# A change to a kernel

A Trainium2 kernel in raw Bass. Each change is traced through the code before it is run; then its result is given, and at the end why.

## The inputs

From the reference program:

~~~python
D_MODEL = 1024
BATCH = 1
SEQ = 256
DEPTH = 2
DEC_BATCH = 8
DEC_SEQ = 1
PAST_LEN = 256
PAGE_SIZE = 128
N_HEADS = 16
HEAD_DIM = D_MODEL // N_HEADS
MOBA_BLOCK = 256
MOBA_TOPK = 3
QUERY_CHUNK = 64
CONV_WIDTH = 31
D_FF = 2816
N_EXPERTS = 8
MOE_TOPK = 2
D_FF_EXPERT = 3584
EXPERT_GROUP = 128
N_ATTN_LAYERS = (DEPTH + 1) // 2
N_CONV_LAYERS = DEPTH // 2
LN_EPS = 1e-5
DEEPNORM_ALPHA = (2 * DEPTH) ** 0.25
DEEPNORM_BETA = (8 * DEPTH) ** -0.25
kernel_name = 'moba_conformer_moe_decoder_step'
~~~

The reference program's inputs, by name, type and shape:

~~~text
x_prompt: float32 [1, 256, 1024]
x_sample: float32 [8, 1, 1024]
cache_k: float32 [1, 20, 128, 16, 64]
cache_v: float32 [1, 20, 128, 16, 64]
state_conv: float32 [1, 8, 30, 1024]
page_table: int32 [8, 2]
c_prompt: float32 [1, 1024]
c_sample: float32 [8, 1024]
ada_w: float32 [2, 1024, 6144]
ada_b: float32 [2, 6144]
ln_g: float32 [2, 2, 1024]
ln_b: float32 [2, 2, 1024]
attn_w_qkv: float32 [1, 1024, 3072]
attn_w_o: float32 [1, 1024, 1024]
conv_w_pw1: float32 [1, 1024, 2048]
conv_b_pw1: float32 [1, 2048]
conv_w_dw: float32 [1, 31, 1024]
conv_b_dw: float32 [1, 1024]
conv_ln_g: float32 [1, 1024]
conv_ln_b: float32 [1, 1024]
conv_w_pw2: float32 [1, 1024, 1024]
conv_b_pw2: float32 [1, 1024]
ffn_w1: float32 [1, 1024, 2816]
ffn_w3: float32 [1, 1024, 2816]
ffn_w2: float32 [1, 2816, 1024]
moe_w_router: float32 [1, 1024, 8]
moe_b_router: float32 [1, 8]
moe_w1: float32 [1, 8, 1024, 3584]
moe_w3: float32 [1, 8, 1024, 3584]
moe_w2: float32 [1, 8, 3584, 1024]
~~~

## The kernel

This version passes the check below. Parts that the changes do not touch are left out, as marked.

~~~python
from contextlib import ExitStack
import concourse.bass as bass
from concourse import mybir
F32 = mybir.dt.float32
F32R = mybir.dt.float32r
I32 = mybir.dt.int32
U32 = mybir.dt.uint32
ALU = mybir.AluOpType
ACT = mybir.ActivationFunctionType
AX = mybir.AxisListType
P = 128
D = 1024
KC = D // P
TP = 256
NS = 8
T = TP + NS
TILES = ((0, 128), (128, 128), (256, NS))
H, HD = 16, 64
PAST = 256
PAGES = PAST // P
# ... lines 21 to 35 left out
RING = 7
SLOTW = 2048
# ... lines 38 to 65 left out
def build(nc, x_prompt, x_sample, cache_k, cache_v, state_conv, page_table, c_prompt, c_sample,
# ... lines 67 to 71 left out
    with ctx:
# ... lines 73 to 75 left out
        def ev(name):
            if name not in sems:
                sems[name] = ctx.enter_context(nc.semaphore(name))
            return sems[name]
        ring = sb("ring", [P, RING, SLOTW])
        xT = sb("xT", [P, KC, T])
        hT = sb("hT", [P, KC, T])
        h_hi = sb("h_hi", [P, KC, T], F32R)
        h_lo = sb("h_lo", [P, KC, T], F32R)
# ... lines 85 to 90 left out
        prm = sb("prm", [P, 512])
        adaT = sb("adaT", [P, 2, 48, 9])
        ident = sb("ident", [P, P])
        ones = sb("ones", [P, P])
        mean_w = sb("mean_w", [P, P])
        before = sb("before", [P, P])
# ... lines 97 to 104 left out
        t8 = sb("t8", [P, KC, NS])
# ... lines 106 to 109 left out
        pages_sb = sb("pages_sb", [1, NS * PAGES], I32)
        arow_sb = sb("arow_sb", [P, 2, 512])
        cT_sb = sb("cT_sb", [P, KC * 32])
        cT = cT_sb[:, :].rearrange("p (c n) -> p c n", n=32)
# ... lines 114 to 118 left out
        def carve(start):
            at = [start]
            def take(n, parts=P):
                a = at[0]
                at[0] += n
                assert at[0] <= arena_end, at[0]
                return arena[0:parts, a:a + n]
# ... lines 126 to 128 left out
        A = carve(0)
# ... lines 130 to 133 left out
        kx_tok = kx.rearrange("p (i n) -> p i n", i=2)
        kx_s = A(D)
# ... lines 136 to 142 left out
        e16 = A(16)
        e8 = A(NS)
        e8T = rstd[0:NS, 0:P]
        slope8 = A(H)
        slope8_c = A(1)
        st_p = A(16)
        ss = A(H, NS)
        t16 = A(H)
# ... lines 151 to 154 left out
        rows = arena[:, r_off:r_off + 512].rearrange("p (i n) -> p i n", i=4)
# ... lines 156 to 231 left out
        y_rows = [ring[:, i, 0:D] for i in range(3)]
        moe.close()
        stream = []
        w_qkv, w_o = attn_w_qkv[0], attn_w_o[0]
        def block(name, w, c0, k0=0, kn=KC, split=True):
            src = w[k0 * P:(k0 + kn) * P, c0:c0 + 256].rearrange("(k p) n -> p k n", p=P)
# ... lines 238 to 256 stand in the diff
        PAGES_AT = ((0, 1), (2, 3), (4,), (5,), (6,), (7,), (), ())
        for c in range(KC):
            if c + 2 < KC:
                qkv_block(KV[c + 2])
            else:
# ... lines 262 to 290 left out
        index = {s[0]: n for n, s in enumerate(stream)}
# ... lines 292 to 294 left out
        split_no = {name: q for q, name in enumerate(splits)}
        used = {}
        freed = {}
        for n, (_n, loads, _who) in enumerate(stream):
            per_pos[n % RING] += 16 * len(loads)
            loaded.append(per_pos[n % RING])
        slot_sem = [ev(f"slot{i}_loaded") for i in range(RING)]
# ... lines 302 to 305 left out
        def slot_of(name, w=256):
            return ring[:, index[name] % RING, :].rearrange("p (k n) -> p k n", n=w)
        def wait_slot(eng, name):
            n = index[name]
            eng.wait_ge(slot_sem[n % RING], loaded[n])
        psum_filled, psum_drained = ev("psum_filled"), ev("psum_drained")
        order = []
# ... lines 313 to 341 left out
        class Steps:
            def __init__(self, eng, sem):
                self.eng, self.sem, self.n, self.open = eng, sem, {}, {}
            def __call__(self, ins, sem=None, by=1):
                sem = self.sem if sem is None else sem
# ... lines 347 to 350 left out
            def add(self, sem, by):
                self.settle()
                self.eng.sem_inc(sem, by)
                self.n[id(sem)] = self.n.get(id(sem), 0) + by
            def reach(self, behind):
                self.eng.wait_ge(self.sem, self.n[id(self.sem)] - behind)
            def settle(self):
                for key, sem in self.open.items():
                    self.eng.wait_ge(sem, self.n[key])
                self.open = {}
            def announce(self, name):
                self.settle()
                self.eng.sem_inc(ev(name), 1)
        @block_.tensor
        def _(pe):
            def group(name):
                n = len(order)
                if n >= NBANK:
                    pe.wait_ge(psum_drained, n - NBANK + 1)
                order.append(name)
                where[name] = n
                return banks[:, n % NBANK, :]
            def filled(ins):
                ins.then_inc(psum_filled, 1)
            def slot_done(name):
                used[index[name]] = (psum_filled, len(order))
            def halves(name, k, m):
                i = (split_no[name] * UNITS + k // 4) % SPLITS
                cols = slice((k % 4) * 256 + m * P, (k % 4) * 256 + (m + 1) * P)
                return w_hi[:, i, cols], w_lo[:, i, cols]
            def wait_split(name):
                pe.wait_ge(ev("w_lo_ready"), UNITS * (split_no[name] + 1))
            def dense(slots, x_hi, x_lo, behind=None):
                for s in slots:
                    wait_split(s)
                    for m in range(2):
                        bk = group((s, m))
                        for k in range(KC):
                            hi, lo = halves(s, k, m)
                            for i, (w, x) in enumerate(((hi, x_hi), (hi, x_lo), (lo, x_hi))):
                                mm = pe.matmul(bk[:, 0:T], w, x[:, k, :], start=(k == 0 and i == 0),
                                               stop=(k == KC - 1 and i == 2))
                        filled(mm)
# ... lines 394 to 410 stand in the diff
                layer, j = pending.pop(0)
                i = layer * 12 + j
                pe.wait_ge(ev("ada_row_kept"), i + 1)
                bk = group(("adaT", layer, j))
                for m in range(4):
                    mm = pe.matmul(bk[:, 9 * m:9 * m + 9], arow[i % 4][:, m * P:(m + 1) * P], fold, start=True, stop=True)
                filled(mm)
            def filler():
                layer, j = todo.pop(0)
# ... lines 420 to 433 left out
            def mean_behind(i, z):
                def behind(s, m):
                    n = behind.n
                    behind.n += 1
                    if n >= 2:
                        mean_chunk(i, z, n - 2)
                behind.n = 0
                return behind
            def norm(i, z, s, rest=(KC - 2, KC - 1), beside=()):
# ... lines 443 to 446 left out
                for part in range(PARTS):
                    pe.wait_ge(ev("ln_squares_ready"), PARTS * i + part + 1)
                    for c in range(KC)[part * KC // PARTS:(part + 1) * KC // PARTS]:
                        mm = pe.matmul(stat2[:, 0:T], mean_w[:, :], s[:, c, :], start=(c == 0), stop=(c == KC - 1))
                mm.then_inc(ev("stats_filled"), 1)
# ... lines 452 to 463 stand in the diff
                mm = pe.transpose(bk[:, 9 * k:9 * k + 9], c_rows[:, k * P:(k + 1) * P], ident[0:9, 0:9])
            filled(mm)
            pe.wait_ge(ev("x_loaded"), 16 * 2)
            for k in range(KC):
                bk = group(("xT", k))
                for i, (t0, tn) in enumerate(TILES):
# ... lines 470 to 483 stand in the diff
            turn("q_s", lambda c: qkT[:, c, TP:T], NS, 2)
            def turn_pair(name, src, g):
                bk = group((name, g))
                for i in range(2):
                    for c in range(2):
                        mm = pe.transpose(bk[:, (2 * i + c) * P:(2 * i + c + 1) * P], src[:, 2 * g + c, i * P:(i + 1) * P], ident[:, :])
                filled(mm)
# ... lines 491 to 564 left out
            for e in range(2):
# ... lines 566 to 577 left out
                for n in range(e, NS, 2):
                    used[index[("V", n)]] = (ev("even_values_used"), 1) if e == 0 else (ev("values_used"), 2)
                if e == 0:
                    attend(KC - 1)
            pe.wait_ge(ev("own_pv_ready"), 1)
            bk = group("attn_s")
            for c in range(KC):
                mm = pe.matmul(bk[:, c * NS:(c + 1) * NS], own_pv[:, c * P:(c + 1) * P], e8, start=True, stop=True)
            filled(mm)
# ... lines 587 to 593 stand in the diff
                    while pending:
                        ada_turn()
            behind = mean_behind(1, zT)
            for cb in range(4):
                two = [group(("f2", cb, m)) for m in range(2)]
                for kb in range(3):
# ... lines 600 to 603 left out
                    for m in range(2):
                        for k in range(min(KC, FM - kb * KC)):
                            hi, lo = halves(name, k, m)
# ... lines 607 to 610 left out
                        if kb == 2:
                            filled(mm)
                    if kb < 2:
                        mm.then_inc(ev("f2_blocks_used"), 1)
                        freed[split_no[name]] = (ev("f2_blocks_used"), 2 * cb + kb + 1)
                    else:
                        freed[split_no[name]] = (psum_filled, len(order))
# ... lines 618 to 624 stand in the diff
                for i in range(PE_TAPS):
                    pe.wait_ge(ev("diag_ready"), c * PE_TAPS + i + 1)
                    j = CW - PE_TAPS + i
                    mm = pe.matmul(bk[:, 0:TP], dw_diag[:, (c * PE_TAPS + i) % DIAGS, :], up[:, c, j:j + TP],
                                   start=(i == 0), stop=(i == PE_TAPS - 1))
                    if i < PE_TAPS - 1:
                        mm.then_inc(ev("diag_used"), 1)
                filled(mm)
# ... lines 633 to 651 left out
            turn("u_p", lambda c: up[:, c, TP:TP + CW - 1], CW - 1, 2)
            turn("u_s", lambda c: us[:, c, :, CW - 1], NS, 2)
            norm(2, ydw, sq, beside=beside_norm[2])
            pe.wait_ge(ev("conv_ready"), 2)
            behind = mean_behind(3, zT)
            dense([("p2", 0)], h_hi, h_lo, behind)
            while pending:
# ... lines 659 to 665 stand in the diff
                pe.matmul(bk[0:tn, 8 * i:8 * i + 8], ones[0:1, 0:tn], br[:, :], start=True, stop=False)
                for k in range(KC):
                    mm = pe.matmul(bk[0:tn, 8 * i:8 * i + 8], hT[:, k, t0:t0 + tn], wr[:, k, :], start=False, stop=(k == KC - 1))
            filled(mm)
            for i, (t0, tn) in enumerate(TILES):
                turn(("h_tok", i), lambda c: hT[:, c, t0:t0 + tn], tn, 2)
            pe.wait_ge(ev("selected_ready"), 1)
            bk = group("ranks")
# ... lines 674 to 680 left out
            pe.wait_ge(psum_drained, len(order))
            pe.sem_inc(ev("moe_units_used"), WBUF)
# ... lines 683 to 695 left out
            def rows_large(d):
                at, _room = row_places(d)
                pe.wait_ge(ev("large_sel_ready"), 1 if d is None else d + 1)
# ... lines 699 to 704 left out
            def cols_large(d):
                at, room = row_places(d)
                for n in range(2):
                    pe.wait_ge(ev("large_rows_kept"), (0 if d is None else 2 * d) + n + 1)
# ... lines 709 to 733 left out
            def turn_large(w, p):
# ... lines 735 to 741 left out
                if CHUNKS[p][1] == 1:
                    pe.sem_inc(ev("moe_gT_filled"), 1)
            def unit(w, n, x_passes, g_passes):
# ... lines 745 to 747 left out
                hi, lo = w_unit(n)
                if kind == "w2":
# ... lines 750 to 752 left out
                    for t in (2 * part, 2 * part + 1):
                        for b in range(2):
                            c = slice((t % 2) * 1024 + b * 512, (t % 2) * 1024 + (b + 1) * 512)
                            for i, (g, y) in enumerate(g_passes(p, t, hi[:, c], lo[:, c])):
                                mm = pe.matmul(out_b[:, b, :], g, y, start=(p == 0 and t == 0 and i == 0),
                                               stop=(p == NCH - 1 and t == 2 * last + 1 and i == len(g_passes(p, t, hi, lo)) - 1),
                                               skip_group_check=True)
                else:
                    bk = h1_b if kind == "w1" else h3_b
                    width = 512 * wide
# ... lines 763 to 782 left out
            def small(w, first=False):
                for n in range(ES):
                    if n == 0:
                        pe.wait_ge(ev("small_x_ready"), w + 1)
                    if n in (8, 20, 32):
                        pe.wait_ge(ev("moe_h1_kept"), NCH * w + 1 + (8, 20, 32).index(n))
                    if n in (12, 24, 34):
                        pe.wait_ge(ev("moe_h3_kept"), NCH * w + 1 + (12, 24, 34).index(n))
# ... lines 791 to 813 left out
            def large(d, w):
                for n in range(ES):
                    if n == 0:
                        pe.wait_ge(ev("large_x_ready"), 2 * d + 2)
                    if n in (8, 20, 32):
                        pe.wait_ge(ev("moe_h1_kept"), NCH * w + 1 + (8, 20, 32).index(n))
                    if n in (12, 24, 34):
                        pe.wait_ge(ev("moe_h3_kept"), NCH * w + 1 + (12, 24, 34).index(n))
# ... lines 822 to 852 left out
        def _(act):
            def see(name):
                n = where[name]
                act.wait_ge(psum_filled, n + 1)
# ... lines 857 to 859 left out
            def norm(i, z, s):
# ... lines 861 to 865 left out
                act.activation(std[:, :], banks[:, 7, 0:T], ACT.Sqrt, bias=eps_t[:, 0:1]).then_inc(ev("ln_std_ready"), 1)
            def split(name):
                q, n = split_no[name], index[name]
                wait_slot(act, name)
                if q >= AHEAD:
                    act.wait_ge(*freed[q - AHEAD])
                size = stream[n][1][0][1]
                for u in range(UNITS):
                    o, e = u * UW, min((u + 1) * UW, size)
                    act.copy(w_hi[:, (q * UNITS + u) % SPLITS, 0:e - o], ring[:, n % RING, o:e]).then_inc(ev("w_hi_ready"), 1)
            def split_behind(name):
                q = split_no[name] + AHEAD
                if q < len(splits):
                    split(splits[q])
# ... lines 880 to 892 stand in the diff
                act.copy(dst, src(see(name))).then_inc(ev("act_kept"), 1)
            def exps(c):
                for hh in range(2):
                    act.wait_ge(ev("scores_ready"), 2 * c + hh + 1)
                    for i, cols in enumerate((slice(0, P), slice(P, 384))):
                        k = 2 * hh + i
                        last = act.activation(P_p[:, hh, cols], S_p[:, hh, cols], ACT.Exp, bias=st_p[:, 4 + k:5 + k],
                                              scale=0.125, accum_out=st_p[:, 8 + k:9 + k])
                        last.then_inc(ev("exps_ready"), 1)
            def attend(c):
                for hh in range(2):
                    act.copy(PT_p[:, hh, :], see(("probsT", c, hh))[:, 0:384]).then_inc(ev("probsT_kept"), 1)
            def keep_attention(c):
                act.copy(attn_hi[:, c, 0:TP], see(("attn", c))[:, 0:TP]).then_inc(ev("attn_hi_ready"), 1)
# ... lines 907 to 926 left out
            act.activation(s_self[:, 5:6], s_self[:, 0:1], ACT.Exp, bias=s_self[:, 3:4],
                           scale=0.125).then_inc(ev("sample_exps_ready"), 1)
# ... lines 929 to 938 left out
            for j in range(FF // 256):
# ... lines 940 to 945 left out
                for m in range(2):
                    act.wait_ge(ev("gm_ready"), 2 * j + m + 1)
                    act.copy(g_hi_f[:, 2 * j + m, :], gm[:, m, :]).then_inc(ev("gm_hi_ready"), 1)
# ... lines 949 to 954 left out
            def diagonals(n0, n1):
                for n in range(n0, n1):
                    c, i = divmod(n, PE_TAPS)
                    if n >= DIAGS:
                        cc, ii = divmod(n - DIAGS, PE_TAPS)
                        if ii == PE_TAPS - 1:
                            act.wait_ge(psum_filled, where[("taps", cc)] + 1)
# ... lines 962 to 964 left out
                    act.activation(dw_diag[:, n % DIAGS, :], ident[:, :], ACT.Copy,
                                   scale=prm[:, PRM_DW + j * KC + c:PRM_DW + j * KC + c + 1]).then_inc(ev("diag_ready"), 1)
            for m in range(KC):
# ... lines 968 to 971 left out
                act.activation(sgc[:, m % 2, :], bk[:, 0:T], ACT.Sigmoid,
                               bias=prm[:, PRM_PW1 + KC + m:PRM_PW1 + KC + m + 1]).then_inc(ev("sigmoid_ready"), 1)
# ... lines 974 to 981 left out
            for half in range(2):
                act.wait_ge(ev("conv_normed"), half + 1)
                for c in range(4 * half, 4 * half + 4):
                    last = act.activation(hT[:, c, :], ydw[:, c, :], ACT.Silu, scale=prm[:, PRM_CLG + c:PRM_CLG + c + 1],
                                          bias=prm[:, PRM_CLB + c:PRM_CLB + c + 1])
                    last.then_inc(ev("conv_silu_ready"), 1)
                act.wait_ge(ev("conv_silu_ready"), 4 * half + 4)
                act.copy(h_hi[:, 4 * half:4 * half + 4, :], hT[:, 4 * half:4 * half + 4, :]).then_inc(ev("h_hi_ready"), 1)
# ... lines 990 to 992 left out
            def cast(w, n):
                act.wait_ge(slot_sem[pos_of(n)], w * (16 * ES // RING) + moe_loaded(n))
                act.wait_ge(ev("moe_units_used"), ES * w + n + 1)
                act.copy(w_unit(n)[0], ring[:, pos_of(n), :]).then_inc(ev("moe_hi_ready"), 1)
            act.wait_ge(ev("u_stored"), 32)
            for i, (t0, tn) in enumerate(TILES):
                for half in range(2):
                    bk = see((("h_tok", i), half))
                    cols = slice(half * 512, (half + 1) * 512)
                    act.copy(h_tok_hi[i][0:tn, cols], bk[0:tn, :]).then_inc(ev("h_tok_hi_ready"), 1)
# ... lines 1003 to 1016 left out
            def keep_large(d):
                at, _room = row_places(d)
                for n in range(2):
                    act.wait_ge(ev("large_x_filled"), (0 if d is None else 2 * d) + n + 1)
                    act.copy(x_m[:, n, :, :].rearrange("p k n -> p (k n)"), flat(at[n])).then_inc(ev("large_x_ready"), 1)
            def keep_out(w):
                act.wait_ge(ev("moe_units_used"), ES * w + WBUF + ES)
                act.copy(out_sb, flat(out_b)).then_inc(ev("moe_out_kept"), 1)
            def used(w, n):
                act.wait_ge(ev("moe_units_used"), ES * w + WBUF + n + 1)
            def small(w, first=False):
                for n in range(ES):
# ... lines 1029 to 1036 left out
                    for p, (j, wide) in enumerate(CHUNKS):
                        if n == LAST_W1[p] + WBUF:
# ... lines 1039 to 1041 left out
                            act.copy(h_rows[:, 0, 0:512 * wide], flat(h1_b)[:, 0:512 * wide]).then_inc(ev("moe_h1_kept"), 1)
                        if n == LAST_W3[p] + WBUF:
                            used(w, LAST_W3[p])
                            act.copy(h_rows[:, 1, 0:512 * wide], flat(h3_b)[:, 0:512 * wide]).then_inc(ev("moe_h3_kept"), 1)
# ... lines 1046 to 1056 left out
            def large(d, w):
                for n in range(ES):
# ... lines 1059 to 1061 left out
                    for p, (j, wide) in enumerate(CHUNKS):
# ... lines 1063 to 1066 left out
                        if n == TURN_AT[p] + WBUF:
                            act.wait_ge(ev("moe_gT_filled"), 2 * (NCH * w + p) + 2)
                            act.copy(g_buf[:, p % 2, 0:512 * wide], flat(t_b)[:, 0:512 * wide]).then_inc(ev("moe_g_hi_ready"), 1)
# ... lines 1070 to 1080 left out
            for half in range(2):
                for i, (t0, tn) in enumerate(TILES):
                    act.copy(y_rows[i][0:tn, half * 512:(half + 1) * 512], see(("y", half, i))[0:tn, :]).then_inc(ev("y_tok_ready"), 1)
        @block_.vector
        def _(dve):
            step = Steps(dve, ev("vector_step"))
            settle, announce = step.settle, step.announce
            taken = [0]
            def take(name):
                n = taken[0]
                assert order[n] == name, (order[n], name)
                taken[0] += 1
                dve.wait_ge(psum_filled, n + 1)
                return banks[:, n % NBANK, :]
            def drained(ins, by=1):
                step(ins, psum_drained, by)
            def ada_row(layer, j):
                bk = take(("ada", layer, j))
                drained(dve.tensor_copy(arow[(layer * 12 + j) % 4], bk[:, :]))
                announce("ada_row_kept")
                pending.append((layer, j))
            def ada_turn():
                layer, j = pending.pop(0)
                bk = take(("adaT", layer, j))
                plus = 1.0 if (4 * j // KC) % 3 else 0.0
                bias = prm[:, layer * 48 + 4 * j:layer * 48 + 4 * j + 4].unsqueeze(2).to_broadcast([P, 4, 9])
                drained(dve.scalar_tensor_tensor(adaT[:, layer, 4 * j:4 * j + 4, :], bk[:, 0:36].rearrange("p (m n) -> p m n", n=9),
                                                 plus, bias, ALU.add, ALU.add))
            def filler():
                layer, j = todo.pop(0)
# ... lines 1111 to 1113 left out
            def col(layer, k, c):
                return adaT[:, layer, k * KC + c, 0:1]
            def cols_s(layer, k):
                return adaT[:, layer, k * KC:(k + 1) * KC, 1:9]
            def split(name):
                q, n = split_no[name], index[name]
                size = stream[n][1][0][1]
                for u in range(UNITS):
                    i, o = (q * UNITS + u) % SPLITS, u * UW
                    e = min(o + UW, size)
                    dve.wait_ge(ev("w_hi_ready"), q * UNITS + u + 1)
                    dve.tensor_tensor(w_lo[:, i, 0:e - o], ring[:, n % RING, o:e], w_hi[:, i, 0:e - o].bitcast(F32),
                                      ALU.subtract).then_inc(ev("w_lo_ready"), 1)
            def split_behind(name):
                q = split_no[name] + AHEAD
                if q < len(splits):
# ... lines 1130 to 1136 stand in the diff
                for half in range(2):
                    s = slice(4 * half, 4 * half + 4)
                    for c in range(4 * half, 4 * half + 4):
                        step(dve.tensor_scalar(hT[:, c, 0:TP], xT[:, c, 0:TP], col(layer, k + 1, c), col(layer, k, c),
                                               ALU.mult, ALU.add))
                    step(dve.tensor_tensor(t8[:, s, :], xT[:, s, TP:T], cols_s(layer, k + 1)[:, s, :], ALU.mult))
                    settle()
                    step(dve.tensor_tensor(hT[:, s, TP:T], t8[:, s, :], cols_s(layer, k)[:, s, :], ALU.add))
                    announce("h_part_ready")
                for half in range(2):
                    low_halves(i, half)
                announce("h_ready")
            def fuse(g, b, layer, k):
                scale, shift = (adaT[:, layer, kk * KC:(kk + 1) * KC, :] for kk in (k + 1, k))
# ... lines 1151 to 1185 left out
            def rstd_ready(i, z):
# ... lines 1187 to 1189 left out
                for part in range(PARTS):
                    c = slice(part * KC // PARTS, (part + 1) * KC // PARTS)
                    step(dve.tensor_tensor(z[:, c, :], z[:, c, :], mean.unsqueeze(1).to_broadcast([P, KC // PARTS, T]), ALU.subtract),
                         ev("ln_centered"))
                dve.wait_ge(ev("ln_std_ready"), i + 1)
                step(dve.reciprocal(rstd[:, :], std[:, :]))
                settle()
            def affine(z, g, b):
                for c in range(KC):
# ... lines 1199 to 1228 stand in the diff
                split_behind(("qkv", j))
            for half in range(2):
                bk = take(("q_s", half))
                drained(dve.tensor_copy(q_s[:, half * 512:(half + 1) * 512], bk[0:NS, :]))
            announce("q_s_ready")
# ... lines 1234 to 1241 left out
            def scores(c):
                for hh in range(2):
                    bk = take(("qk_scores", c, hh))
                    slope = 2.0 ** (-8.0 * (2 * c + hh + 1) / H)
                    drained(dve.scalar_tensor_tensor(S_p[:, hh, :], dist_p, 8.0 * slope, bk[:, 0:384], ALU.mult, ALU.add))
# ... lines 1247 to 1253 left out
            def sample_scores(c):
# ... lines 1255 to 1257 left out
                for half in range(2):
                    bk = take(("q_all", c, half))
                    drained(dve.tensor_tensor(prod, K[:, :, half * 512:(half + 1) * 512],
# ... lines 1261 to 1275 left out
            def attend(c):
# ... lines 1277 to 1282 left out
                drained(dve.tensor_tensor(attn_lo[:, c, 0:TP], bk[:, 0:TP], attn_hi[:, c, 0:TP].bitcast(F32), ALU.subtract))
            def sample_rows(name, rows_s):
                for half in range(2):
                    bk = take((name, half))
                    drained(dve.tensor_copy(rows_s[:, half * 512:(half + 1) * 512], bk[0:NS, :]))
# ... lines 1288 to 1294 left out
            def sample_max():
                bk = take("self_s")
                drained(dve.tensor_tensor(t16, bk[:, 0:H], e16, ALU.mult))
# ... lines 1298 to 1305 left out
            for n in range(KC):
# ... lines 1307 to 1314 left out
                for i in PAGES_AT[n]:
                    sample_scores(i)
                    if i == NS - 1:
                        dve.sem_inc(ev("sample_scores_ready"), 1)
# ... lines 1319 to 1325 left out
                if n == KC - 2:
# ... lines 1327 to 1329 left out
                    drained(dve.scalar_tensor_tensor(S_s, dist_s, slope8_c, bk[:, 0:PAST], ALU.mult, ALU.add))
# ... lines 1331 to 1408 left out
            def tap(j, c):
                ins = dve.scalar_tensor_tensor(ydw[:, c, 0:TP], up[:, c, j:j + TP], w_dw(j, c), ydw[:, c, 0:TP], ALU.mult, ALU.add)
# ... lines 1411 to 1419 left out
            for j in range(4):
                pair = (2 * j, 2 * j + 1)
                ba = [take((("p1", j), m)) for m in range(2)]
                for m in range(2):
# ... lines 1424 to 1426 left out
                    bias = prm[:, PRM_PW1 + c:PRM_PW1 + c + 1]
# ... lines 1428 to 1487 left out
            def lower(w, n):
                dve.wait_ge(ev("moe_hi_ready"), ES * w + n + 1)
                hi, lo = w_unit(n)
# ... lines 1491 to 1638 left out
            def small(w, first=False):
                for n in range(ES):
# ... lines 1641 to 1659 left out
                    for p, (j, wide) in enumerate(CHUNKS):
# ... lines 1661 to 1665 left out
                        if n == min(TURN_AT[p] + WBUF + 1, ES - 2):
                            dve.wait_ge(ev("moe_g_hi_ready"), NCH * w + p + 1)
                            g = g_buf[:, p % 2, 0:512 * wide].rearrange("p (t s n) -> p t s n", s=2, n=SMALL)
                            dve.tensor_tensor(g[:, :, 1, :], g_cols[:, 0:256 * wide].rearrange("p (t n) -> p t n", n=SMALL),
                                              g[:, :, 0, :].bitcast(F32), ALU.subtract).then_inc(ev("moe_g_lo_ready"), 1)
            def large(d, w):
                for n in range(ES):
# ... lines 1673 to 1688 left out
                    for p, (j, wide) in enumerate(CHUNKS):
                        rows = h_rows[:, 0, 0:512 * wide]
                        if n == LAST_W3[p] + WBUF:
                            dve.wait_ge(ev("moe_units_used"), ES * w + WBUF + LAST_W3[p] + 1)
                            dve.wait_ge(ev("moe_h1_kept"), NCH * w + p + 1)
                            dve.tensor_tensor(rows, rows, flat(h3_b)[:, 0:512 * wide], ALU.mult).then_inc(ev("moe_h3_kept"), 1)
                        if n == min(TURN_AT[p] + WBUF + 1, ES - 2):
                            dve.wait_ge(ev("moe_g_hi_ready"), NCH * w + p + 1)
                            dve.tensor_tensor(g_buf[:, p % 2, 1024:1024 + 512 * wide], flat(t_b)[:, 0:512 * wide],
                                              g_buf[:, p % 2, 0:512 * wide].bitcast(F32), ALU.subtract).then_inc(ev("moe_g_lo_ready"), 1)
# ... lines 1699 to 1710 left out
            for half in range(2):
# ... lines 1712 to 1714 left out
                for c in range(4 * half, 4 * half + 4):
                    g, b = PRM_LNG + 3 * KC + c, PRM_LNB + 3 * KC + c
                    step(dve.tensor_scalar(xT[:, c, :], zT[:, c, :], prm[:, g:g + 1], prm[:, b:b + 1], ALU.mult, ALU.add))
                announce("y_ready")
        @block_.sync
# ... lines 1720 to 1726 stand in the diff
                    (rows[0:32, 1, :], ln_b.rearrange("l s (c p) -> (l s c) p", p=P)),
                    (rows[32:48, 1, :], conv_b_pw1.rearrange("l (c p) -> (l c) p", p=P)),
                    (rows[48:56, 1, :], conv_b_dw.rearrange("l (c p) -> (l c) p", p=P)),
                    (rows[56:64, 1, :], conv_ln_g.rearrange("l (c p) -> (l c) p", p=P)),
                    (rows[64:72, 1, :], conv_ln_b.rearrange("l (c p) -> (l c) p", p=P)),
                    (rows[72:80, 1, :], conv_b_pw2.rearrange("l (c p) -> (l c) p", p=P)),
# ... lines 1733 to 1740 stand in the diff
                if n >= RING:
                    name, _loads, who = stream[n - RING]
                    if who == "dve":
                        sp.wait_ge(ev("key_slots_used"), name[1] + 1)
                    elif who == "split":
                        sp.wait_ge(ev("w_lo_ready"), UNITS * (split_no[name] + 1))
                    else:
# ... lines 1748 to 1753 stand in the diff
                        dst = ring[:, n % RING, at:at + width].rearrange("p (k n) -> p k n", k=kn)
                    else:
                        seq, g = page
                        if (seq, g) not in phys_of:
                            sp.wait_ge(ev("pages_loaded"), 16)
                            i = seq * PAGES + g
                            phys_of[seq, g] = sp.value_load(pages_sb[0:1, i:i + 1], min_val=0, max_val=src.shape[0] - 1)
                        phys = phys_of[seq, g]
                        dst = ring[:, n % RING, at:at + width]
                        src = src[bass.ds(phys, 1)].rearrange("o s h d -> (o s) (h d)")
                    sp.dma_start(dst, src).then_inc(slot_sem[n % RING], 16)
            def expert_load(e, s):
                kind, p, part = EXPERT_SLOTS[s]
                j, wide = CHUNKS[p]
                if kind == "w2":
                    f0 = j * 512 + part * 256
                    src = moe_w2[0][bass.ds(e, 1), f0:f0 + 256, :].rearrange("o (k p) n -> p (o k) n", p=P)
                else:
                    w = moe_w1 if kind == "w1" else moe_w3
                    rows = SLOTW // (512 * wide) * P
                    src = w[0][bass.ds(e, 1), part * rows:(part + 1) * rows, j * 512:(j + wide) * 512].rearrange("o (k p) n -> p (o k) n", p=P)
                dst = ring[:, pos_of(s), :].rearrange("p (k n) -> p k n", n=src.shape[-1])
                sp.dma_start(dst, src).then_inc(slot_sem[pos_of(s)], 16)
            def expert(e, w, s):
                sp.wait_ge(ev("moe_lo_ready"), ES * w + s - RING + 1)
# ... lines 1779 to 1785 left out
            sp.wait_ge(ev("moe_list_ready"), 1)
# ... lines 1787 to 1793 left out
            for half in range(2):
                cols = slice(half * 512, (half + 1) * 512)
                for i, (t0, tn) in enumerate(TILES):
                    sp.wait_ge(ev("y_tok_ready"), 3 * half + i + 1)
                    dst = y_prompt[0, t0:t0 + tn, cols] if i < 2 else y_sample[:, 0, cols]
                    sp.dma_start(dst, y_rows[i][0:tn, cols]).then_inc(ev("y_stored"), 16)
            sp.wait_ge(ev("y_stored"), 16 * 6)
        @block_.gpsimd
        def _(pool):
            step = Steps(pool, ev("pool_step"))
            def do(ins):
                step(ins)
                step.settle()
# ... lines 1807 to 1812 stand in the diff
            do(pool.affine_select(out=before[:, :], in_=before[:, :], compare_op=ALU.is_gt, fill=0.0,
                                  base=0, pattern=[[1, P]], channel_multiplier=-1))
            do(pool.iota(iota_slot[:, :], pattern=[[1, P]], base=0, channel_multiplier=0, allow_small_or_imprecise_dtypes=True))
            do(pool.iota(iota_e[:, :], pattern=[[1, NE]], base=0, channel_multiplier=0, allow_small_or_imprecise_dtypes=True))
            do(pool.iota(iota_place[:, :], pattern=[[1, LIST]], base=0, channel_multiplier=0, allow_small_or_imprecise_dtypes=True))
# ... lines 1818 to 1842 left out
            pool.sem_inc(ev("constants_ready"), 1)
            def store(dst, src, name="kv_stored"):
                pool.dma_start(dst, src).then_inc(ev(name), 16)
# ... lines 1846 to 1869 left out
            pool.sem_inc(ev("moe_constants_ready"), 1)
# ... lines 1871 to 1880 left out
def kernel(**inputs):
# ... lines 1882 to 1887 left out
    for name in _INS:
        a = _np.ascontiguousarray(inputs[name])
        arrays[f"in_{name}_dram"] = a
        args.append(nc.dram_tensor(f"in_{name}_dram", a.shape, _mybir.dt.from_np(a.dtype), kind="ExternalInput").ap())
    for i, (shape, dtype) in enumerate(_OUTS):
        dt = _mybir.dt.from_np(_np.dtype(dtype))
        args.append(nc.dram_tensor(f"out_{i}_dram", shape, dt, kind="ExternalOutput").ap())
# ... lines 1895 to 1897 left out
~~~

## The check

Each version is built for the chip and then run in the instruction-level simulator with its race detector on. The run must end, and the outputs must be finite and agree with the reference within bounds. A version can fail by a data race, a semaphore race, a deadlock, NaN or inf, wrong values, a read of memory that it has not written, or a refusal by the build. The simulator fills memory that was never written with NaN and refuses most reads of bytes that still belong to an earlier tile.

## Change 1, to the kernel above

~~~diff
--- before.py
+++ after.py
@@ -238,19 +238,22 @@
             stream.append((name, [(0, kn * 256, kn, src, None)], "split" if split else "pe"))
         def ada(layer, j):
             for half in range(2):
-                block(("ada", layer, j, half), ada_w[layer], j * 512 + half * 256, split=False)
+                src = ada_w[layer][half * 512:(half + 1) * 512, j * 512:(j + 1) * 512].rearrange("(k p) n -> p k n", p=P)
+                stream.append((("ada", layer, j, half), [(0, SLOTW, 4, src, None)], "pe"))
         def pages(name, cache, n, consumer):
             stream.append((name, [(g * D, D, 1, cache, (n, g)) for g in range(PAGES)], consumer))
         fillers = [(0, j) for j in range(4, 12)] + [(1, j) for j in range(12)]
         beside_norm = [fillers[KC + 4 * i:KC + 4 * i + 4] for i in range(3)]
-        for j in range(4):
-            ada(0, j)
         def qkv_block(j):
             block(("qkv", j), w_qkv, j * 256)
         def wo_block(j):
             block(("wo", j), w_o, j * 256)
         KV = [4 + i // 2 + 4 * (i % 2) for i in range(KC)]
-        for j in range(4):
+        for j in range(3):
+            ada(0, j)
+        qkv_block(0)
+        ada(0, 3)
+        for j in range(1, 4):
             qkv_block(j)
         qkv_block(KV[0])
         qkv_block(KV[1])
@@ -394,17 +397,42 @@
                         if behind is not None:
                             behind(s, m)
                     freed[split_no[s]] = (psum_filled, len(order))
+            def dense_first(s, stage, at, behind=None, low_at=None):
+                low_at = low_at or at
+                wait_split(s)
+                two = [group((s, m)) for m in range(2)]
+                for k in range(KC):
+                    pe.wait_ge(ev(stage + "_hi_ready"), at(k))
+                    for m in range(2):
+                        hi, lo = halves(s, k, m)
+                        pe.matmul(two[m][:, 0:T], hi, h_hi[:, k, :], start=(k == 0), stop=False, skip_group_check=True)
+                        pe.matmul(two[m][:, 0:T], lo, h_hi[:, k, :], start=False, stop=False, skip_group_check=True)
+                for m in range(2):
+                    for k in range(KC):
+                        if m == 0:
+                            pe.wait_ge(ev(stage + "_lo_ready"), low_at(k))
+                        hi, _lo = halves(s, k, m)
+                        mm = pe.matmul(two[m][:, 0:T], hi, h_lo[:, k, :], start=False, stop=(k == KC - 1), skip_group_check=True)
+                    filled(mm)
+                    if behind is not None:
+                        behind(s, m)
+                freed[split_no[s]] = (psum_filled, len(order))
             pending = []
+            ada_first_half = [0]
             def ada_rows(layer, j):
                 bk = group(("ada", layer, j))
                 for half in range(2):
                     name = ("ada", layer, j, half)
                     wait_slot(pe, name)
-                    for k in range(KC):
-                        r = slice(32 * (k % 4), 32 * (k % 4) + 32)
-                        mm = pe.matmul(bk[r, half * 256:(half + 1) * 256], cT[:, k, :], slot_of(name)[:, k, :],
-                                       start=(k < 4), stop=(k >= 4), skip_group_check=True)
-                    slot_done(name)
+                    for k in range(4):
+                        mm = pe.matmul(bk[32 * k:32 * k + 32, :], cT[:, 4 * half + k, :], slot_of(name, 512)[:, k, :],
+                                       start=(half == 0), stop=(half == 1), skip_group_check=True)
+                    if half == 0:
+                        mm.then_inc(ev("ada_first_half_used"), 1)
+                        ada_first_half[0] += 1
+                        used[index[name]] = (ev("ada_first_half_used"), ada_first_half[0])
+                    else:
+                        slot_done(name)
                 filled(mm)
                 pending.append((layer, j))
             def ada_turn():
@@ -452,12 +480,7 @@
                 for f in beside[1:]:
                     ada_rows(*f)
             stat, stat2 = banks[:, 6, :], banks[:, 7, :]
-            pe.wait_ge(ev("constants_ready"), 1)
-            pe.wait_ge(ev("params_loaded"), 16 * 10)
-            bk = group("prm")
-            for i, r in enumerate((128, 80, 128, 120)):
-                mm = pe.transpose(bk[:, i * P:i * P + r], rows[0:r, i, :], ident[0:r, 0:r])
-            filled(mm)
+            pe.wait_ge(ev("ident_ready"), 1)
             pe.wait_ge(ev("silu_c_ready"), 1)
             bk = group("cT")
             for k in range(KC):
@@ -470,14 +493,21 @@
                     src = kx_tok[:, i, k * P:(k + 1) * P] if i < 2 else kx_s[0:NS, k * P:(k + 1) * P]
                     mm = pe.transpose(bk[:, t0:t0 + tn], src, ident[0:tn, 0:tn])
                 filled(mm)
+            pe.wait_ge(ev("params_loaded"), 16 * 10)
+            bk = group("prm")
+            for i, r in enumerate((128, 80, 128, 120)):
+                mm = pe.transpose(bk[:, i * P:i * P + r], rows[0:r, i, :], ident[0:r, 0:r])
+            filled(mm)
             pe.wait_ge(ev("cT_ready"), 1)
             for j in range(4):
                 ada_rows(0, j)
                 if len(pending) > 1:
+                    if j == 1:
+                        pe.wait_ge(ev("constants_ready"), 1)
                     ada_turn()
             ada_turn()
-            pe.wait_ge(ev("h_ready"), 1)
-            dense([("qkv", j) for j in range(4)], h_hi, h_lo)
+            dense_first(("qkv", 0), "qkv_x", lambda k: k // 4 * 5 + 2 + k % 4, low_at=lambda k: k // 4 + 1)
+            dense([("qkv", j) for j in range(1, 4)], h_hi, h_lo)
             def kept(name):
                 pe.wait_ge(psum_drained, where[name] + 1)
             kept((("qkv", 3), 1))
@@ -587,7 +617,7 @@
             pe.wait_ge(ev("attn_ready"), 1)
             dense([("wo", j) for j in range(4)], attn_hi, attn_lo, mean_behind(0, zT))
             norm(0, zT, sq, beside=beside_norm[0])
-            pe.wait_ge(ev("h_ready"), 2)
+            pe.wait_ge(ev("h_ready"), 1)
             for j in range(FF // 256):
                 dense([("f1", j), ("f3", j)], h_hi, h_lo)
                 if j == 0:
@@ -618,7 +648,7 @@
                         behind(name, 0)
                         behind(name, 1)
             norm(1, zT, sq, beside=beside_norm[1])
-            pe.wait_ge(ev("h_ready"), 3)
+            pe.wait_ge(ev("h_ready"), 2)
             def taps(c):
                 pe.wait_ge(ev("u_chunk_ready"), c // 2 + 1)
                 bk = group(("taps", c))
@@ -659,7 +689,7 @@
                 ada_turn()
             dense([("p2", j) for j in range(1, 4)], h_hi, h_lo, behind)
             norm(3, zT, sq)
-            pe.wait_ge(ev("h_ready"), 4)
+            pe.wait_ge(ev("h_ready"), 3)
             pe.wait_ge(ev("router_loaded"), 32)
             bk = group("logits")
             for i, (t0, tn) in enumerate(TILES):
@@ -880,13 +910,21 @@
             def operand(i):
                 for half in range(2):
                     c = slice(4 * half, 4 * half + 4)
-                    act.wait_ge(ev("h_part_ready"), 2 * i + half + 1)
+                    act.wait_ge(ev("h_part_ready"), 2 * i + half - 1)
                     act.copy(h_hi[:, c, :], hT[:, c, :]).then_inc(ev("h_hi_ready"), 1)
             act.wait_ge(ev("c_loaded"), 32)
             act.activation(c_rows, c_rows, ACT.Silu).then_inc(ev("silu_c_ready"), 1)
             split(("qkv", 0))
+            for half in range(2):
+                act.wait_ge(ev("first_modulation_ready"), half + 1)
+                for c in range(4 * half, 4 * half + 4):
+                    act.activation(h_hi[:, c, 0:TP], xT[:, c, 0:TP], ACT.Identity, bias=adaT[:, 0, c, 0:1],
+                                   scale=adaT[:, 0, KC + c, 0:1]).then_inc(ev("qkv_x_hi_ready"), 1)
+                    if c % 4 == 0:
+                        h = slice(4 * half, 4 * half + 4)
+                        act.wait_ge(ev("first_samples_ready"), half + 1)
+                        act.copy(h_hi[:, h, TP:T], hT[:, h, TP:T]).then_inc(ev("qkv_x_hi_ready"), 1)
             split(("qkv", 1))
-            operand(0)
             for j in range(4):
                 split_behind(("qkv", j))
             def keep(name, dst, src):
@@ -1130,7 +1168,7 @@
                     split(splits[q])
             def low_halves(i, half):
                 c = slice(4 * half, 4 * half + 4)
-                dve.wait_ge(ev("h_hi_ready"), 2 * i + half + 1)
+                dve.wait_ge(ev("h_hi_ready"), 2 * i + half - 1)
                 step(dve.tensor_tensor(h_lo[:, c, :], hT[:, c, :], h_hi[:, c, :].bitcast(F32), ALU.subtract))
             def modulate(i, layer, k):
                 settle()
@@ -1199,30 +1237,46 @@
                     step(dve.tensor_scalar(xT[:, c, :], z[:, c, :], prm[:, g + c:g + c + 1], prm[:, b + c:b + c + 1],
                                            ALU.mult, ALU.add))
                 announce("ln_done")
-            dve.wait_ge(ev("constants_ready"), 1)
-            bk = take("prm")
-            step(dve.tensor_copy(prm[:, 0:208], bk[:, 0:208]))
-            drained(dve.tensor_copy(prm[:, 256:504], bk[:, 256:504]))
-            step(dve.tensor_tensor(t16, e16, slope8, ALU.mult))
-            settle()
-            step(dve.tensor_reduce(slope8_c, t16, AX.X, ALU.add))
+            step(dve.memset(cT, 0.0))
+            settle()
             bk = take("cT")
-            step(dve.memset(cT, 0.0))
-            settle()
             drained(dve.tensor_copy(cT[:, :, 0:9], bk[:, 0:72].rearrange("p (c n) -> p c n", n=9)))
             announce("cT_ready")
             for k in range(KC):
                 bk = take(("xT", k))
                 drained(dve.tensor_copy(xT[:, k, :], bk[:, 0:T]))
+            bk = take("prm")
+            step(dve.tensor_copy(prm[:, 0:208], bk[:, 0:208]))
+            drained(dve.tensor_copy(prm[:, 256:504], bk[:, 256:504]))
+            settle()
+            def first_modulation(half):
+                announce("first_modulation_ready")
+                s = slice(4 * half, 4 * half + 4)
+                step(dve.tensor_tensor(t8[:, s, :], xT[:, s, TP:T], cols_s(0, 1)[:, s, :], ALU.mult))
+                settle()
+                step(dve.tensor_tensor(hT[:, s, TP:T], t8[:, s, :], cols_s(0, 0)[:, s, :], ALU.add), ev("first_samples_ready"))
+                for c in range(4 * half, 4 * half + 4):
+                    step(dve.tensor_scalar(hT[:, c, 0:TP], xT[:, c, 0:TP], col(0, 1, c), col(0, 0, c), ALU.mult, ALU.add))
             pending = []
             for j in range(4):
+                if j == 3:
+                    split(("qkv", 0))
                 ada_row(0, j)
                 if len(pending) > 1:
                     ada_turn()
+            first_modulation(0)
             ada_turn()
-            split(("qkv", 0))
-            modulate(0, 0, 0)
+            first_modulation(1)
+            settle()
+            for half in range(2):
+                s = slice(4 * half, 4 * half + 4)
+                dve.wait_ge(ev("qkv_x_hi_ready"), 5 * half + 5)
+                step(dve.tensor_tensor(h_lo[:, s, :], hT[:, s, :], h_hi[:, s, :].bitcast(F32), ALU.subtract), ev("qkv_x_lo_ready"))
             split(("qkv", 1))
+            dve.wait_ge(ev("constants_ready"), 1)
+            step(dve.tensor_tensor(t16, e16, slope8, ALU.mult))
+            settle()
+            step(dve.tensor_reduce(slope8_c, t16, AX.X, ALU.add))
             for j in range(4):
                 for m in range(2):
                     drained(dve.tensor_copy(qkT[:, 2 * j + m, :], take((("qkv", j), m))[:, 0:T]))
@@ -1720,7 +1774,15 @@
         def _(sp):
             sp.dma_start(c_rows[0:1, :], c_prompt).then_inc(ev("c_loaded"), 16)
             sp.dma_start(c_rows[1:9, :], c_sample).then_inc(ev("c_loaded"), 16)
-            sp.dma_start(pages_sb[:, :], page_table.rearrange("(o n) g -> o (n g)", o=1)).then_inc(ev("pages_loaded"), 16)
+            def stream_loads(n):
+                _name, loads, _who = stream[n]
+                for at, width, kn, src, _page in loads:
+                    dst = ring[:, n % RING, at:at + width].rearrange("p (k n) -> p k n", k=kn)
+                    sp.dma_start(dst, src).then_inc(slot_sem[n % RING], 16)
+            stream_loads(0)
+            sp.dma_start(kx_tok, x_prompt[0].rearrange("(i p) d -> p i d", p=P)).then_inc(ev("x_loaded"), 16)
+            sp.dma_start(kx_s[0:NS, :], x_sample[:, 0, :]).then_inc(ev("x_loaded"), 16)
+            stream_loads(1)
             for dst, src in (
                     (rows[0:96, 0, :], ada_b.rearrange("l (r p) -> (l r) p", p=P)),
                     (rows[96:128, 0, :], ln_g.rearrange("l s (c p) -> (l s c) p", p=P)),
@@ -1733,8 +1795,9 @@
                     (rows[0:128, 2, :], conv_w_dw.rearrange("l j (c p) -> (l j c) p", p=P)[0:128, :]),
                     (rows[0:120, 3, :], conv_w_dw.rearrange("l j (c p) -> (l j c) p", p=P)[128:248, :])):
                 sp.dma_start(dst, src).then_inc(ev("params_loaded"), 16)
-            sp.dma_start(kx_tok, x_prompt[0].rearrange("(i p) d -> p i d", p=P)).then_inc(ev("x_loaded"), 16)
-            sp.dma_start(kx_s[0:NS, :], x_sample[:, 0, :]).then_inc(ev("x_loaded"), 16)
+            for n in range(2, RING):
+                stream_loads(n)
+            sp.dma_start(pages_sb[:, :], page_table.rearrange("(o n) g -> o (n g)", o=1)).then_inc(ev("pages_loaded"), 16)
             sp.dma_start(wr[:, :, :], moe_w_router[0].rearrange("(k p) e -> p k e", p=P)).then_inc(ev("router_loaded"), 16)
             sp.dma_start(br[:, :], moe_b_router).then_inc(ev("router_loaded"), 16)
             def ring_free(n):
@@ -1748,6 +1811,8 @@
                         sp.wait_ge(*used[n - RING])
             phys_of = {}
             for n, (_name, loads, _who) in enumerate(stream):
+                if n < RING:
+                    continue
                 ring_free(n)
                 for at, width, kn, src, page in loads:
                     if page is None:
@@ -1807,6 +1872,7 @@
             do(pool.memset(ident[:, :], 0.0))
             do(pool.affine_select(out=ident[:, :], in_=ident[:, :], compare_op=ALU.not_equal, fill=1.0,
                                   base=0, pattern=[[-1, P]], channel_multiplier=1))
+            pool.sem_inc(ev("ident_ready"), 1)
             do(pool.memset(ones[:, :], 1.0))
             do(pool.memset(mean_w[:, :], 1.0 / D))
             do(pool.memset(before[:, :], 1.0))
~~~

### Trace

1. Hunks in order.
- Stream: each ada slot becomes 512 rows by 512 columns; order is now ada 0..2, qkv0, ada 3, qkv1..3.
- PE: `dense_first` is new; `ada_rows` is rewritten with `ada_first_half_used`.
- PE prologue: `ident_ready` replaces `constants_ready`; prm moves after xT; `constants_ready` is waited at j==1; `dense_first(("qkv",0),...)` is called.
- PE `h_ready` waits 2, 3, 4 become 1, 2, 3.
- ACT: `operand` thresholds fall by 2; new Identity activations write h_hi and count `qkv_x_hi_ready`; `operand(0)` goes.
- DVE: `low_halves` threshold falls by 2; the prologue is reordered; `first_modulation` is new; `modulate(0,0,0)` goes.
- SP: x and slots 0..6 load earlier, pages_sb later; the main loop skips n < 7.
- Pool: increments `ident_ready`.

2. Ada shapes. The load is `(0, SLOTW, 4, src, None)`; src has 512 rows as k=4 by p=128, n=512, and 4*512 = 2048 = SLOTW. `slot_of(name, 512)` views the slot the same way. Half 0 pairs k 0..3 with cT chunks 0..3; half 1 uses `4 * half + k`, chunks 4..7, which are rows 512..1023. The output is 512 fp32, one bank exactly.

3. Does the accumulation lose a partial? In half 0 each k has `start=True` on partitions 32k..32k+31, its own quadrant. The Trainium skill states that first_mm clears the bits of the bank for the quadrants written only, so k=1 does not clear k=0's bits. Half 1 adds with start False in the same four quadrants. Quadrant q holds chunks q and q+4, exactly the old sum, so `fold` stays valid.

4. Ring. Stream indices: ada0 0,1; ada1 2,3; ada2 4,5; qkv0 6; ada3 7,8; qkv1 9, qkv2 10, qkv3 11; KV blocks 12, 13. `stream_loads(0..6)` fills slots 0..6, all with page None. n=7 waits `used[0]` = (`ada_first_half_used`, 1), attached to the k=3 matmul of half 0; the skill says matmuls complete in program order, so k 0..2 have finished reading. n=8 waits `used[1]` = psum_filled for group ada0. n=9 waits first-half count 2; n=11 count 3; n=13 waits `w_lo_ready` of qkv0. Each load adds 16, as `per_pos` counts. Nothing in this chain waits on a later load: ada0..2 and qkv0 are all in the first seven.

5. Group order against `take`. PE opens cT (0), xT (1..8), prm (9), ada0 (10), ada1 (11), adaT0 (12), ada2 (13), adaT1 (14), ada3 (15), adaT2 (16), adaT3 (17), then qkv0 m=0 and m=1 (18, 19). DVE takes cT, eight xT, prm, then rows and turns through the same `len(pending) > 1` rule, the last turn, and later `take((("qkv", j), m))`. The assert holds. `dense_first` fills m=0 before m=1, so psum_filled still matches the numbering.

6. Is anything read before its constant exists? Transposes need ident: the increment follows two `do` calls, each settling. `fold`'s first use is ada_turn at j==1, after `pe.wait_ge(ev("constants_ready"), 1)`. mean_w, e8 and ones are used later on PE. DVE reads e16 and slope8 only after its moved wait. cT is memset, settled, then copied, and `announce("cT_ready")` precedes PE's ada_rows. prm is copied and settled before ada_turn's bias reads it.
DVE now writes xT, prm, cT and the first arow slots before constants are complete. Pool's lines 1818 to 1842 and some buffer definitions are left out; no printed pool line touches those buffers.

7. Modulation columns. Turn j writes adaT chunks 4j..4j+3. `first_modulation(0)` needs shift chunks 0..3 and scale chunks 8..11. In the j=3 trip, ada_row 3 is appended and the pop handles (0,2), chunks 8..11, so these are written; `announce` settles them. Then ada_turn writes 12..15 and `first_modulation(1)` reads 4..7 and 12..15. ACT's half 0 reads chunks 0..3 and 8..11 while DVE writes 12..15: disjoint.

8. Counts on `qkv_x_hi_ready`. Half 0: c=0 gives 1, the sample copy gives 2, c=1..3 give 3, 4, 5. Half 1: 6, 7, 8, 9, 10. `at(k)`: k=0 waits 2, k=3 waits 5, k=4 waits 7, k=7 waits 10. Every wait covers both the prompt columns of chunk k and the sample columns of its half, ACT being strict FIFO. DVE waits 5 and 10 before subtracting and raises `qkv_x_lo_ready` to 1, 2; `low_at` is 1 for k<4, else 2. `m == 1` needs no wait, since PE has passed them at m=0.

9. Does ACT race on hT? It reads hT[.., TP:T] after `first_samples_ready`, carried by that very instruction; DVE then writes hT[.., 0:TP], other bytes. t8 is settled between its write and read. Prompt columns of h_hi come from xT by one fused rounding while hT has two, but h_lo is hT minus the actual h_hi, so hi plus lo still gives hT. Before the h_lo subtraction stands `settle()`, covering hT. Identity with [P,1] bias and scale from SBUF and an F32R destination is legal for ScalarE.

10. Could ACT and DVE block each other? ACT: Silu, split qkv0 (slot 6 only), modulation halves, split qkv1. DVE: split qkv0 before ada_row 3 needs only ACT's split; `first_modulation(0)` and (1) need no ACT result; the h_lo waits need ACT's ten increments, which need only DVE work already issued. split(1) then follows on both. PE's dense_first needs w_lo of qkv0, then the hi and lo counts. `split_behind(("qkv",0))` uses `freed`, set at dense_first's end to 20 groups. No cycle.

11. Two interleaved banks: 18 and 19 are consecutive numbers, so different banks; `start=(k == 0)` falls only on the first hi matmul of each bank, and the lo product after it adds. The six products per chunk pair equal those of `dense`. The last has stop and `filled`.

12. Removed increments. `modulate(0,...)` gave h_ready 1, h_part_ready 2, and `operand(0)` gave h_hi_ready 2. PE's h_ready waits fall by 1; `2 * i + half - 1` gives 1, 2 for i=1 and 3, 4 for i=2. The conv copies then bring h_hi_ready to 6, which i=3 in `low_halves` would wait for. Further waits on these names, if any, lie in left-out lines and are not judged. No printed wait keeps an old count.

13. Weighing. No fault was met. The riskiest new access is PE reading h_hi chunk by chunk while ACT still writes it; `pe.wait_ge(ev(stage + "_hi_ready"), at(k))` with 2..5 and 7..10 closes it. What remains is unseen: aliasing of early-written buffers with pool scratch and unprinted semaphore thresholds. The forecast is a pass.

Verdict before the run: it passes the check (chance of passing: 87 in 100).

### Result

The version passed the check.

## Why change 1 passed

A near version deadlocked:

~~~text
DeadlockException: Deadlock detected!
simulate(): machine quiescent with 14 timeline(s) still parked — deadlock:
  Core 0: DVE waits for ACT, ACT waits for DVE.
  The program has branches, so an instruction said to be still to come may never run.
  Core 0: DVE is stuck at I-9011 (TensorTensor, kernel.py:1172): h_hi_ready (Sem183) is 0 and must be >= 3. ACT I-6732 (TensorCopy, kernel.py:914) would add 1, but ACT is stuck at it; 5 more instructions would add to it.
  Core 0: ACT is stuck at I-6732 (TensorCopy, kernel.py:914): h_part_ready (Sem182) is 1 and mu
~~~

From that version to this one:

~~~diff
--- before.py
+++ after.py
@@ -618,5 +618,5 @@
             dense([("wo", j) for j in range(4)], attn_hi, attn_lo, mean_behind(0, zT))
             norm(0, zT, sq, beside=beside_norm[0])
-            pe.wait_ge(ev("h_ready"), 2)
+            pe.wait_ge(ev("h_ready"), 1)
             for j in range(FF // 256):
                 dense([("f1", j), ("f3", j)], h_hi, h_lo)
@@ -649,5 +649,5 @@
                         behind(name, 1)
             norm(1, zT, sq, beside=beside_norm[1])
-            pe.wait_ge(ev("h_ready"), 3)
+            pe.wait_ge(ev("h_ready"), 2)
             def taps(c):
                 pe.wait_ge(ev("u_chunk_ready"), c // 2 + 1)
@@ -690,5 +690,5 @@
             dense([("p2", j) for j in range(1, 4)], h_hi, h_lo, behind)
             norm(3, zT, sq)
-            pe.wait_ge(ev("h_ready"), 4)
+            pe.wait_ge(ev("h_ready"), 3)
             pe.wait_ge(ev("router_loaded"), 32)
             bk = group("logits")
@@ -911,5 +911,5 @@
                 for half in range(2):
                     c = slice(4 * half, 4 * half + 4)
-                    act.wait_ge(ev("h_part_ready"), 2 * i + half + 1)
+                    act.wait_ge(ev("h_part_ready"), 2 * i + half - 1)
                     act.copy(h_hi[:, c, :], hT[:, c, :]).then_inc(ev("h_hi_ready"), 1)
             act.wait_ge(ev("c_loaded"), 32)
@@ -1169,5 +1169,5 @@
             def low_halves(i, half):
                 c = slice(4 * half, 4 * half + 4)
-                dve.wait_ge(ev("h_hi_ready"), 2 * i + half + 1)
+                dve.wait_ge(ev("h_hi_ready"), 2 * i + half - 1)
                 step(dve.tensor_tensor(h_lo[:, c, :], hT[:, c, :], h_hi[:, c, :].bitcast(F32), ALU.subtract))
             def modulate(i, layer, k):
~~~

The easiest place to break is the bookkeeping around removed work. `modulate(0, 0, 0)` and `operand(0)` carried two `h_part_ready` increments, two `h_hi_ready` increments and one `h_ready`. The new prologue counts `first_modulation_ready`, `first_samples_ready`, `qkv_x_hi_ready` and `qkv_x_lo_ready` instead, so every later threshold on the old names must fall by the same amounts. The rule is from the code: these are cumulative counts.

The passing version subtracts them: `2 * i + half - 1` in `operand` and `low_halves`, and `h_ready` waits of 1, 2 and 3. For i = 1, half 0, `operand` asks for 1.

The near version kept `2 * i + half + 1`. Its message shows ACT parked in that copy with `h_part_ready` at 1, and DVE at the subtraction wanting `h_hi_ready` >= 3 with 0 reached. Three is exactly i = 1, half 0; ACT's own threshold is cut off, and the formula gives 3. ACT has made none of the copies that raise `h_hi_ready`, so DVE cannot proceed; DVE is in program order, and with `h_part_ready` at 1 its next announcement must lie behind that wait, in code left out here (the printed `modulate` announces both halves first). With the lowered formula, the count of 1 already releases ACT.

The PE waits of 2, 3 and 4 would be one too high as well; the message does not name them, and that fault alone was not run.

The trace in hindsight. The forecast was right. Step 12 decided it: it subtracts the two `h_part_ready`, two `h_hi_ready` and one `h_ready` increments from the waits and gets 1, 2 for i=1. Steps 4, 5 and 8 recount correctly: n=11 needs first-half count 3, qkv0 takes groups 18 and 19, and `at(k)` runs 2 to 5 and 7 to 10. Steps 6 and 12 left doubts on unprinted lines: scratch aliasing and other waits on the old names. The pass settles both for the simulated run, not for the chip.

To carry over. When a change replaces the first round of a repeated stage with new semaphores, count the increments that left the old names and check that every later wait on them, on each engine, falls by that number.
